# A change to a kernel

A Trainium2 kernel in Tile for eight cores. Each change is traced through the code before it is run; then its result is given, and at the end why.

## The inputs

From the reference program:

~~~python
D_MODEL = 1024
BATCH = 1
SEQ = 256
DEPTH = 2
HEAD_DIM = 64
N_HEADS = D_MODEL // HEAD_DIM
H_FOX = N_HEADS // 4
H_DSA = N_HEADS // 4
H_DIL = N_HEADS // 4
H_MOBA = N_HEADS - H_FOX - H_DSA - H_DIL
IDX_HEADS = 8
IDX_DIM = 32
DSA_TOPK = 256
DIL_PATTERNS = ((128, 1), (512, 4), (2048, 16))
MOBA_BLOCK = 256
MOBA_TOPK = 3
Q_BLOCK = 128
MOBA_Q_BLOCK = 64
D_FF = 4 * D_MODEL
ROPE_THETA = 10000.0
LN_EPS = 1e-5
DEEPNORM_ALPHA = (2.0 * DEPTH) ** 0.25
DEEPNORM_BETA = (8.0 * DEPTH) ** -0.25
ATTN_SCALE = HEAD_DIM ** -0.5
SPLIT_SIZES = (
    H_FOX * HEAD_DIM, H_FOX * HEAD_DIM, H_FOX * HEAD_DIM, H_FOX,
    H_DSA * HEAD_DIM, H_DSA * HEAD_DIM, H_DSA * HEAD_DIM,
    IDX_HEADS * IDX_DIM, IDX_DIM, IDX_HEADS,
    H_DIL * HEAD_DIM, H_DIL * HEAD_DIM, H_DIL * HEAD_DIM,
    H_MOBA * HEAD_DIM, H_MOBA * HEAD_DIM, H_MOBA * HEAD_DIM,
)
D_IN = sum(SPLIT_SIZES)
kernel_name = "hymba_style_fox_dsa_dilated_moba_trunk"
F32 = jnp.float32
def setup_float32(seed: int = 0) -> dict:
    key = jax.random.key(0)
    ks = jax.random.split(key, 11)
    nrm = jax.random.normal
    x = nrm(ks[0], (BATCH, SEQ, D_MODEL), F32)
    w_in = nrm(ks[1], (DEPTH, D_MODEL, D_IN), F32) * D_MODEL ** -0.5
    b_f = 3.0 + 0.5 * nrm(ks[2], (DEPTH, H_FOX), F32)
    w_o = nrm(ks[3], (DEPTH, D_MODEL, D_MODEL), F32) * (D_MODEL ** -0.5 * DEEPNORM_BETA)
    ln1_g = 1.0 + 0.02 * nrm(ks[4], (DEPTH, D_MODEL), F32)
    ln1_b = 0.02 * nrm(ks[5], (DEPTH, D_MODEL), F32)
    w_up = nrm(ks[6], (DEPTH, D_MODEL, D_FF), F32) * D_MODEL ** -0.5
    w_down = nrm(ks[7], (DEPTH, D_FF, D_MODEL), F32) * (D_FF ** -0.5 * DEEPNORM_BETA)
    ln2_g = 1.0 + 0.02 * nrm(ks[8], (DEPTH, D_MODEL), F32)
    ln2_b = 0.02 * nrm(ks[9], (DEPTH, D_MODEL), F32)
    return {"x": x, "w_in": w_in, "b_f": b_f, "w_o": w_o, "ln1_g": ln1_g, "ln1_b": ln1_b,
            "w_up": w_up, "w_down": w_down, "ln2_g": ln2_g, "ln2_b": ln2_b}
def setup_float32(seed=0):
    import zlib
    import numpy as np
    out = dict(_drawn_inputs(seed))
    spreads = {}
    factors = {'b_f': 27.544}
    for name, (base, spread) in spreads.items():
        noise = np.random.default_rng([zlib.crc32(name.encode()), seed]).standard_normal(out[name].shape)
        drawn = base * np.exp(spread * noise) if base else spread * noise
        out[name] = __import__('jax').numpy.asarray(drawn.astype(out[name].dtype))
    for name, factor in factors.items():
        out[name] = (out[name] * factor).astype(out[name].dtype)
    return out
def setup_inputs():
    return {k: jnp.asarray(v).astype(jnp.bfloat16) for k, v in setup_float32(0).items()}
~~~

## The kernel

This version passes the check below.

~~~python
import math
import numpy as np
import ml_dtypes
import concourse.bass as bass
from concourse import mybir
ALL = ("core_a", "core_b", "hbm")
G = [list(range(8))]
BF = mybir.dt.bfloat16
F32 = mybir.dt.float32
ACT = mybir.ActivationFunctionType
ALU = mybir.AluOpType
AX = mybir.AxisListType
NEG = -1.0e30
EPS = 1e-5
ALPHA = 4.0 ** 0.25
T = 256
D = 1024
EARLY = ["IDENT", "REPL", "SELL", "MASKH", "KCS", "SELM"]
EARLY_COLS = [128, 128, 32, 16, 256, 256]
LATE = ["COS", "SIN", "PERM"]
LATE_COLS = [256, 256, 128]
BIAS = ["CAUS", "DHI", "DLO"]
BIAS_COLS = [256, 256, 256]
FP = ["CMASK", "SELF"]
FP_COLS = [128, 128]
OWN = ["COSI", "SINI"]
OWN_COLS = [32, 32]
def _place(names, cols, which):
    out, off = {}, 0
    for n, c in zip(names, cols):
        out[n] = (which, off, off + c)
        off += c
    return out, off
P_EARLY, N_EARLY = _place(EARLY, EARLY_COLS, 0)
P_LATE, N_LATE = _place(LATE, LATE_COLS, 1)
P_FP, N_FP = _place(FP, FP_COLS, 2)
P_OWN, N_OWN = _place(OWN, OWN_COLS, 3)
P_BIAS, N_BIAS = _place(BIAS, BIAS_COLS, 4)
PLACE = {**P_EARLY, **P_LATE, **P_FP, **P_OWN, **P_BIAS}
def input_shard_spec():
    return {
        "w_up": (None, None, ALL),
        "w_down": (None, ALL, None),
    }
def _tables():
    arrs = [np.zeros((8, 128, n), np.float64) for n in (N_EARLY, N_LATE, N_FP, N_OWN, N_BIAS)]
    t = np.arange(T)
    p = np.arange(128)
    inv64 = 10000.0 ** (-np.arange(32) / 32.0)
    inv32 = 10000.0 ** (-np.arange(16) / 16.0)
    for r in range(8):
        kind = r // 2
        def b(n, rows=slice(None)):
            which, lo_, hi_ = PLACE[n]
            return arrs[which][r, rows, lo_:hi_]
        if kind == 0:
            b("COS")[:] = 1.0
        else:
            ang = inv64[p % 32][:, None] * t[None, :]
            b("COS")[:] = np.cos(ang)
            b("SIN")[:] = np.sin(ang) * np.where((p % 64) < 32, 1.0, -1.0)[:, None]
        q, k = (32 * r + p % 32)[:, None], t[None, :]
        causal = k <= q
        cnt = (causal & (q - k <= 128)) * 1 + (causal & ((q - k) % 4 == 0)) + (causal & ((q - k) % 16 == 0))
        dil = np.where(cnt > 0, np.log(np.maximum(cnt, 1)), NEG)
        hi = dil.astype(ml_dtypes.bfloat16).astype(np.float64)
        b("DHI")[:] = hi
        b("DLO")[:] = np.where(dil > -1, dil - hi, 0.0)
        b("CAUS")[:] = np.where(causal, 0.0, NEG)
        b("PERM")[p, (p // 64) * 64 + (p % 64 + 32) % 64] = 1.0
        b("IDENT")[p, p] = 1.0
        b("REPL")[p % 32, p] = 1.0
        b("SELL")[p, p % 32] = 1.0
        for g in range(2):
            b("MASKH")[p, g * 8 + 4 * g + p // 32] = 1.0
        for c in range(2):
            b("SELM")[32 * c + p % 32, 128 * c + p] = 1.0
        e = np.arange(32)
        angk = inv32[e % 16][:, None] * t[None, :]
        b("KCS", slice(0, 32))[:] = np.cos(angk)
        b("KCS", slice(32, 64))[:] = np.sin(angk) * np.where(e < 16, -1.0, 1.0)[:, None]
        rows = np.arange(64)
        kk = (rows // 32)[:, None] * 128 + np.arange(128)[None, :]
        qq = 32 * r + (rows % 32)[:, None]
        b("CMASK", slice(0, 64))[:] = np.where(kk <= qq, -kk * 1e-30, NEG)
        own = 32 * r + np.arange(32)
        ango = own[:, None] * inv32[e % 16][None, :]
        b("COSI", slice(0, 32))[:] = np.cos(ango)
        b("SINI", slice(0, 32))[:] = np.sin(ango) * np.where(e < 16, -1.0, 1.0)[None, :]
        for h in range(4):
            b("SELF")[64 + h, 32 * h:32 * h + 32] = 1.0
    return arrs[0].astype(ml_dtypes.bfloat16), arrs[1].astype(ml_dtypes.bfloat16), \
        arrs[2].astype(np.float32), arrs[3].astype(np.float32), arrs[4].astype(ml_dtypes.bfloat16)
def kernel(tc, ins, outs):
    nc = tc.nc
    tabs = [nc.inline_tensor(a, name=f"tab{i}") for i, a in enumerate(_tables())]
    pid = nc.partition_id()
    x_d = ins["x"].rearrange("a t d -> (a t) d")
    w_in, w_o, w_up, w_dn = ins["w_in"], ins["w_o"], ins["w_up"], ins["w_down"]
    kind = pid // 2
    par = pid % 2
    off_q = kind * 768 + ((kind + 3) // 4) * 4 + (kind // 2) * 296 + par * 128
    with tc.sbuf_pool(name="w", bufs=1) as wp, tc.sbuf_pool(name="act", bufs=1) as ap, \
            tc.sbuf_pool(name="one", bufs=1) as one, tc.psum_pool(name="ps", bufs=7) as pp, \
            tc.psum_pool(name="warm", bufs=1) as pw, \
            tc.manual_schedule(engines={mybir.EngineType.PE, mybir.EngineType.SP, mybir.EngineType.DVE, mybir.EngineType.Activation}):
        def ps(dt=F32):
            return pp.tile([128, 512 if dt == F32 else 1024], dt, tag="ps", name="ps")
        def after(dma, inst):
            if inst is not None:
                tc.add_manual_dep(dma.ins, inst.ins.name,
                                  mybir.DependencyInfo(mybir.DependencyClass.Sync, mybir.DependencyReason.DATA),
                                  reason="load window")
        W = [{}, {}]
        def load_qkv(l, nms, gate=None):
            wl = w_in[l].rearrange("(o p) c -> p o c", p=128)
            for nm in nms:
                W[l][nm] = wp.tile([128, 8, 128], BF, name=f"w{nm}{l}")
                after(nc.sync.dma_start(out=W[l][nm][:], in_=wl[:, :, bass.ds(off_q + "qkv".index(nm) * 256, 128)]), gate)
        def load_proj(l, gate=None):
            d = W[l]
            wl = w_in[l].rearrange("(o p) c -> p o c", p=128)
            d["idx"] = wp.tile([128, 8, 296], BF, name=f"widx{l}")
            d["kif"] = wp.tile([128, 8, 68], BF, name=f"wkif{l}")
            after(nc.sync.dma_start(out=d["idx"][:], in_=wl[:, :, 1540:1836]), gate)
            d["fa"] = wp.tile([128, 8, 4], BF, name=f"wfa{l}")
            if l == 1:
                nc.sync.dma_start(out=d["fa"][:], in_=wl[:, :, 768:772])
            nc.gpsimd.tensor_copy(d["kif"][:, :, 0:32], d["idx"][:, :, 256:288])
            nc.gpsimd.tensor_copy(d["kif"][:, :, 32:48], d["idx"][:, :, 272:288])
            nc.gpsimd.tensor_copy(d["kif"][:, :, 48:64], d["idx"][:, :, 256:272])
            if l == 1:
                join_fa(1)
        def join_fa(l):
            nc.gpsimd.tensor_copy(W[l]["kif"][:, :, 64:68], W[l]["fa"][:])
        def load_mat(l, nm, src, n, c, pieces, gate=None, part=None):
            if nm not in W[l]:
                W[l][nm] = wp.tile([128, n, c], BF, name=f"w{nm}{l}")
            t = W[l][nm]
            src = src.rearrange("(o p) c -> p o c", p=128)
            step = n // pieces
            for i in part if part is not None else range(pieces):
                sl = slice(i * step, (i + 1) * step)
                after(nc.sync.dma_start(out=t[:, sl, :], in_=src[:, sl, :]), gate)
        xown_r = one.tile([32, D], BF, name="xown_r")
        nc.sync.dma_start(out=xown_r[:], in_=x_d[bass.ds(pid * 32, 32), :])
        tb_s = []
        for nm, n, dt_ in (("ce", N_EARLY, BF), ("cl", N_LATE, BF), ("cf", N_FP, F32), ("ci", N_OWN, F32), ("cb", N_BIAS, BF)):
            tb_s.append(one.tile([128, n], dt_, name=nm))
        def load_tab(eng, i, rows=128):
            eng.dma_start(out=tb_s[i][0:rows, :], in_=tabs[i][bass.ds(pid, 1), 0:rows, :].rearrange("a p c -> (a p) c"))
        nc.vector.memset(tb_s[2][:], 0.0)
        load_tab(nc.scalar, 0)
        load_proj(0)
        xrow = one.tile([128, 2, D], BF, name="xrow")
        nc.sync.dma_start(out=xrow[:, 1, :], in_=x_d[128:256, :])
        load_qkv(0, "k")
        load_tab(nc.sync, 1)
        load_qkv(0, "q")
        load_qkv(0, "v")
        load_tab(nc.sync, 4, 32)
        nc.scalar.dma_start(out=xrow[:, 0, :], in_=x_d[0:128, :])
        load_tab(nc.scalar, 3, 32)
        nc.scalar.dma_start(out=W[0]["fa"][:], in_=w_in[0].rearrange("(o p) c -> p o c", p=128)[:, :, 768:772])
        join_fa(0)
        nc.scalar.preload_act_table_set("natural_log_exp_and_others")
        load_tab(nc.scalar, 2, 68)
        H = slice(64, 68)
        bfb = one.tile([128, 2], BF, name="bfb")
        nc.gpsimd.dma_start(out=bfb[H, :], in_=ins["b_f"].rearrange("l c -> c l"))
        vecs = one.tile([64, 128], BF, name="vecs")
        for i, nm in enumerate(("ln1_g", "ln1_b", "ln2_g", "ln2_b")):
            nc.gpsimd.dma_start(out=vecs[16 * i:16 * i + 16, :], in_=ins[nm].rearrange("l (o p) -> (l o) p", p=128))
        load_mat(0, "o", w_o[0], 8, D, 8, part=(4, 5))
        brow = one.tile([64, 2, 256], BF, name="brow")
        for j in range(2):
            nc.gpsimd.dma_start(out=brow[32 * j:32 * j + 32], in_=ins["ln2_b"][1:2, :].rearrange("l (i j d) -> l j i d", i=2, j=2)[:, j].to_broadcast([32, 2, 256]))
        def C(n, rows=slice(None)):
            which, lo, hi = PLACE[n]
            return tb_s[which][rows, lo:hi]
        R32 = slice(0, 32)
        R64 = slice(0, 64)
        ident = C("IDENT")
        onesr = one.tile([128, T], F32, name="onesr")
        nc.vector.memset(onesr[:], 1.0)
        fr = one.tile([128, T], F32, name="fr")
        fl = one.tile([128, T], F32, name="fl")
        fs = one.tile([128, T], F32, name="fs")
        nc.gpsimd.memset(fs[:], 0.0)
        tri = one.tile([128, T], F32, name="tri")
        nc.gpsimd.affine_select(out=tri[:], in_=onesr[:], pattern=[[1, T]], compare_op=ALU.is_ge, fill=0.0,
                                base=0, channel_multiplier=-1)
        qs = []
        for l in range(2):
            qs_l = one.tile([128, 8, 2, 32], BF, name=f"qs{l}")
            nc.gpsimd.memset(qs_l[:], 0.0)
            qs.append(qs_l)
        onesd = one.tile([128, 128], BF, name="onesd")
        nc.gpsimd.memset(onesd[:], 1.0 / D)
        aid = one.tile([128, 128], BF, name="aid")
        nc.gpsimd.tensor_scalar(aid[:], ident, ALPHA, None, ALU.mult)
        filler = one.tile([128, 512], BF, name="filler")
        nc.vector.memset(filler[:], 0.0)
        def warm(n, cols=512):
            wt = pw.tile([128, 512], F32, tag="warm", name="wt")
            mms = [nc.tensor.matmul(wt[:, 0:cols], filler[:, 0:128], filler[:, 0:cols], start=True, stop=True) for _ in range(n)]
            return mms[-1]
        warm(9)
        xo = []
        for i in range(2):
            tp = ps(BF)
            for o in range(4):
                oo = 4 * i + o
                nc.tensor.transpose(tp[:, 32 * o:32 * o + 32], xown_r[:, 128 * oo:128 * oo + 128], ident[0:32, 0:32])
            xo_i = one.tile([128, 4, 32], BF, name=f"xo_in{i}")
            nc.vector.tensor_copy(xo_i[:].rearrange("p o t -> p (o t)"), tp[:, 0:128])
            xo.append(xo_i)
        xT = []
        for i in range(2):
            xT_i = one.tile([128, 8, 4, 32], BF, name=f"xT_in{i}")
            xT.append(xT_i)
        def transpose_x(s):
            for i in range(2):
                tp = ps(BF)
                for o in range(4):
                    oo = 4 * i + o
                    nc.tensor.transpose(tp[:, 128 * o:128 * o + 128], xrow[:, s, 128 * oo:128 * oo + 128], ident)
                dst = xT[i][:, 4 * s:4 * s + 4, :, :].rearrange("p r o t -> p o r t")
                src = tp[:, 0:512].rearrange("p (o r t) -> p o r t", o=4, r=4)
                (nc.vector.tensor_copy if i == 0 else nc.scalar.copy)(dst, src)
        gb = one.tile([128, 4, 2, 8], F32, name="gb")
        gbb = one.tile([128, 2, 8], BF, name="gbb")
        bff = one.tile([128, 2], F32, name="bff")
        nbff = one.tile([128, 2], F32, name="nbff")
        def prep_vectors():
            gbp = ps(BF)
            nc.tensor.transpose(gbp[:, 0:64], vecs[:], ident[0:64, 0:64])
            nc.vector.tensor_copy(gb[:].rearrange("p a l o -> p (a l o)"), gbp[:, 0:64])
            nc.gpsimd.tensor_copy(gbb[:], gb[:, 1])
        stream = [0]
        def exchange(dst, src, **kw):
            stream[0] += 1
            with tc.collective(replica_groups=G, shared_outs=[dst[:]], sems=1, stream=f"s{stream[0]}") as cc:
                (recv,) = cc.sems
                inc = cc.remote_dma_broadcast_einops(dst[:], src[:], remote_sem=recv, **kw)
                cc.wait_inc(recv, inc, acquire=[dst[:]])
        def gather_x(halves, nm):
            out = []
            for i in range(2):
                full = one.tile([128, 8, 4, 32], BF, name=f"{nm}{i}")
                exchange(full, halves[i], repeat="R p o t -> S p R o t")
                out.append(full)
            return out
        def flat(t):
            return t[:].rearrange("p o t -> p (o t)")
        def layer_norm(parts, l, which, nm):
            z = ap.tile([128, 8, 32], BF, name="z")
            sq = ap.tile([128, 8, 32], BF, name="sq")
            for i, (bank, lo, hi) in enumerate(parts):
                src = bank[:, 0:32 * (hi - lo)].rearrange("p (o t) -> p o t", t=32)
                if i == 0:
                    nc.vector.tensor_copy(z[:, lo:hi], src)
                    nc.vector.tensor_tensor(sq[:, lo:hi], z[:, lo:hi], z[:, lo:hi], ALU.mult)
                else:
                    nc.scalar.copy(z[:, lo:hi], src)
                    nc.scalar.activation(sq[:, lo:hi], src, ACT.Square)
            st, st2 = ps(), ps()
            if which == 0:
                warm(1)
            for o in range(8):
                nc.tensor.matmul(st[:, 0:32], onesd[:], z[:, o, :], start=(o == 0), stop=(o == 7))
            for o in range(8):
                mm = nc.tensor.matmul(st2[:, 0:32], onesd[:], sq[:, o, :], start=(o == 0), stop=(o == 7))
            sh = [128, 4, 32]
            ms = ap.tile([128, 32], F32, name="ms")
            m2 = ap.tile([128, 32], F32, name="m2")
            nc.scalar.activation(m2[:], st[:, 0:32], ACT.Square)
            nc.scalar.copy(ms[:], st[:, 0:32])
            var = ap.tile([128, 32], F32, name="var")
            lv = ap.tile([128, 32], F32, name="lv")
            rs = ap.tile([128, 32], F32, name="rs")
            zc, zg, xn, full = [], [], [], []
            fold = which == 0
            last = which == 1 and l == 1
            for i in range(2):
                zc.append(ap.tile(sh, F32, name=f"zc{i}"))
                zg.append(ap.tile(sh, BF if last else F32, name=f"zg{i}"))
                xn.append(one.tile(sh, BF, name=f"{nm}{i}"))
            def center(eng, i):
                eng.tensor_tensor(zc[i][:], z[:, 4 * i:4 * i + 4], ms[:].unsqueeze(1).to_broadcast(sh), ALU.subtract)
            def gain(eng, i):
                gi = gb[:, 2 * which, l, 4 * i:4 * i + 4]
                eng.tensor_tensor(zg[i][:], zc[i][:], gi.unsqueeze(2).to_broadcast(sh), ALU.mult)
            def shift(eng, dst, src, i):
                bi = gb[:, 2 * which + 1, l, 4 * i:4 * i + 4]
                eng.tensor_tensor(dst[:], src[:], bi.unsqueeze(2).to_broadcast(sh), ALU.add)
            center(nc.gpsimd, 1)
            gain(nc.gpsimd, 1)
            nc.vector.scalar_tensor_tensor(var[:], st2[:, 0:32], EPS, m2[:], ALU.add, ALU.subtract)
            center(nc.vector, 0)
            nc.scalar.activation(lv[:], var[:], ACT.Ln)
            gain(nc.vector, 0)
            if last:
                nc.scalar.activation(rs[:], lv[:], ACT.Exp, scale=-0.5)
                rsT = ap.tile([64, 32], F32, name="rsT")
                nc.vector.transpose(rsT[:], rs[R64, :])
                warm(4)
                return zg, rsT
            nc.scalar.activation(rs[:], lv[:], ACT.Exp, scale=-0.5)
            rb_ = rs[:].unsqueeze(1).to_broadcast(sh)
            if fold:
                for i in range(2):
                    nc.vector.tensor_tensor(xn[i][:], zg[i][:], rb_, ALU.mult)
                for i in range(2):
                    full.append(one.tile(sh, BF, name=f"{nm}b{i}"))
                    shift(nc.gpsimd, full[i], xn[i], i)
            else:
                zr = [ap.tile(sh, F32, name=f"zr{i}") for i in range(2)]
                for i in range(2):
                    nc.vector.tensor_tensor(zr[i][:], zg[i][:], rb_, ALU.mult)
                    shift(nc.vector, xn[i], zr[i], i)
            warm(6)
            return xn, full
        o_gate = None
        for l in range(2):
            w = W[l]
            ip, wip = ps(), ps()
            for o in range(8):
                mm = nc.tensor.matmul(ip[0:32, 0:256], xo[o // 4][:, o % 4, :],
                                      w["idx"][:, o, 0:256], start=(o == 0), stop=(o == 7))
                nc.tensor.matmul(wip[0:32, 0:8], xo[o // 4][:, o % 4, :], w["idx"][:, o, 288:296], start=(o == 0), stop=(o == 7))
                fmm = mm if o == 0 else fmm
            if l == 1:
                load_mat(1, "o", w_o[1], 8, D, 8, gate=fmm, part=(4, 5, 6, 7, 0))
                warm(1)
            wi = ap.tile([32, 8], BF, name="wi")
            nc.scalar.copy(wi[:], wip[0:32, 0:8])
            s3 = [32, 8, 32]
            s4 = [32, 8, 2, 16]
            ra = ap.tile(s3, F32, name="ra")
            rb = ap.tile(s4, F32, name="rb")
            qi3 = ip[0:32, 0:256].rearrange("p (h e) -> p h e", h=8)
            qi4 = ip[0:32, 0:256].rearrange("p (h g e) -> p h g e", h=8, g=2)
            if l == 0:
                transpose_x(0)
                transpose_x(1)
            nc.vector.tensor_tensor(ra[:], qi3, C("COSI", R32).unsqueeze(1).to_broadcast(s3), ALU.mult)
            sn = C("SINI", R32).rearrange("p (g e) -> p g e", g=2)
            nc.vector.tensor_tensor(rb[:], qi4[:, :, ::-1, :], sn.unsqueeze(1).to_broadcast(s4), ALU.mult)
            wp_ = ps()
            nc.tensor.matmul(wp_[:, 0:8], C("REPL", R32), wi[:], start=True, stop=True)
            wm = ap.tile([128, 2, 8], F32, name="wm")
            nc.vector.tensor_tensor(wm[:], C("MASKH").rearrange("p (g h) -> p g h", g=2),
                                    wp_[:, 0:8].unsqueeze(1).to_broadcast([128, 2, 8]), ALU.mult)
            qir = ap.tile(s3, BF, name="qir")
            nc.vector.tensor_tensor(qir[:], ra[:], rb[:].rearrange("p h g e -> p h (g e)"), ALU.add)
            wc = ap.tile([128, 2], F32, name="wc")
            nc.vector.tensor_reduce(wc[:], wm[:], AX.X, ALU.add)
            qiT = ap.tile([64, 256], BF, name="qiT")
            nc.vector.transpose(qiT[0:32, :], qir[:].rearrange("p h e -> p (h e)"))
            nc.scalar.copy(qiT[32:64, :], qiT[0:32, :])
            def project(nm, out, part=range(8)):
                mms = [nc.tensor.matmul(out, w[nm][:, o, :], xT[o // 4][:, :, o % 4, :], start=(o == 0), stop=(o == 7)) for o in part]
                return mms[len(mms) // 2]
            kp = ps()
            project("kif", kp[0:68, 0:256])
            kk = ap.tile([64, 256], BF, name="kk")
            nc.vector.tensor_tensor(kk[:], kp[R64, 0:256], C("KCS", R64), ALU.mult)
            Lw = ap.tile([128, 2, 32], BF, name="Lw")
            for g in range(2):
                nc.vector.tensor_scalar(Lw[:, g, :], C("SELL"), wc[:, g:g + 1], None, ALU.mult)
            fn = ap.tile([128, 256], F32, name="fn")
            def rope(nm):
                p_ = ps()
                a1 = ap.tile([128, 256], BF, name=nm + "a1")
                a2 = ap.tile([128, 256], BF, name=nm + "a2")
                def proj(part):
                    project(nm, p_[:, 0:256], part)
                def cos():
                    nc.vector.tensor_tensor(a1[:], p_[:, 0:256], C("COS"), ALU.mult)
                def sin():
                    nc.vector.tensor_tensor(a2[:], p_[:, 0:256], C("SIN"), ALU.mult)
                pb = ap.tile([128, 256], BF, name=nm + "pb")
                def copy():
                    nc.scalar.copy(pb[:], p_[:, 0:256])
                def cos_copy():
                    nc.vector.tensor_tensor(a1[:], pb[:], C("COS"), ALU.mult)
                def sin_copy():
                    nc.vector.tensor_tensor(a2[:], pb[:], C("SIN"), ALU.mult)
                def join():
                    r_ = ps()
                    nc.tensor.matmul(r_[:, 0:256], ident, a1[:], start=True, stop=False)
                    nc.tensor.matmul(r_[:, 0:256], C("PERM"), a2[:], start=False, stop=True)
                    return r_
                return (proj, cos, sin, join) if nm == "k" else (proj, copy, cos_copy, sin_copy, join)
            kown = one.tile([128, 256], BF, name=f"kown{l}")
            kall = one.tile([128, 8, 256], BF, name=f"kall{l}")
            qall = one.tile([128, 8, 2, 32], BF, name=f"qall{l}")
            vown = one.tile([128, 2, 128], BF, name=f"vown{l}")
            vall = one.tile([128, 8, 2, 128], BF, name=f"vall{l}")
            def send_k(rk):
                nc.scalar.copy(kown[:], rk[:, 0:256])
                exchange(kall, kown, repeat="R p k -> S p R k")
            def send_q(rq):
                for j in range(2):
                    hs = slice(64 * j, 64 * j + 64)
                    nc.scalar.mul(qs[l][hs, :, j, :], rq[hs, 0:256].rearrange("p (r t) -> p r t", r=8), 0.125)
                exchange(qall, qs[l], rearrange="R p S j t -> S p R j t")
            vT = ap.tile([128, 256], BF, name="vT")
            def project_v():
                vp = ps()
                return vp, project("v", vp[:, 0:256])
            def send_v(vp):
                nc.scalar.copy(vT[:], vp[:, 0:256])
                vtp = ps(BF)
                for c in range(2):
                    mm = nc.tensor.transpose(vtp[:, 128 * c:128 * c + 128], vT[:, 128 * c:128 * c + 128], ident)
                nc.scalar.copy(vown[:].rearrange("p s e -> p (s e)"), vtp[:, 0:256])
                exchange(vall, vown, repeat="R p c e -> S p R c e")
                return mm
            rel = ap.tile([128, 2, 256], BF, name="rel")
            isps = [ps(), ps()]
            def index_scores():
                for g in range(2):
                    nc.tensor.matmul(isps[g][:, 0:256], qiT[:, 128 * g:128 * g + 128], kk[:], start=True, stop=True)
            def index_relu():
                nc.scalar.activation(rel[:, 0, :], isps[0][:, 0:256], ACT.Relu)
                nc.vector.tensor_scalar(rel[:, 1, :], isps[1][:, 0:256], 0.0, None, ALU.max)
            fe = ap.tile([128, 256], F32, name="fe")
            lfe = ap.tile([128, 2, 128], F32, name="lfe")
            def forget_gate():
                if l == 0:
                    nc.scalar.copy(bff[H, :], bfb[H, :])
                    nc.scalar.mul(nbff[H, :], bfb[H, :], -1.0)
                nc.scalar.activation(fn[H, :], kp[H, 0:256], ACT.Abs, bias=bff[H, l:l + 1])
                nc.scalar.activation(fr[H, :], kp[H, 0:256], ACT.Relu, bias=nbff[H, l:l + 1], scale=-1.0)
            def forget():
                nc.scalar.activation(fe[H, :], fn[H, :], ACT.Exp, scale=-1.0)
                nc.scalar.activation(fl[H, :], fe[H, :], ACT.Ln, bias=1.0)
                nc.gpsimd.tensor_tensor(fs[H, :], fr[H, :], fl[H, :], ALU.add)
            def forget_rows():
                lp = ps()
                for c in range(2):
                    mm = nc.tensor.matmul(lp[:, 128 * c:128 * c + 128], fs[:, 128 * c:128 * c + 128], C("SELF"), start=True, stop=True)
                nc.scalar.copy(lfe[:].rearrange("p c q -> p (c q)"), lp[:, 0:256])
                return mm
            sc = ap.tile([64, 128], F32, name="sc")
            scp = ps()
            def index_sum_mm():
                for c in range(2):
                    for g in range(2):
                        nc.tensor.matmul(scp[32 * c:32 * c + 32, 0:128], Lw[:, g, :], rel[:, g, 128 * c:128 * c + 128],
                                         start=(g == 0), stop=(g == 1))
            def index_sum_add():
                nc.vector.tensor_tensor(sc[:], scp[0:64, 0:128], C("CMASK", R64), ALU.add)
            def index_sum():
                index_sum_mm()
                index_sum_add()
            top = ap.tile([64, 64], F32, name="top")
            wk = ap.tile([64, 128], F32, name="wk")
            def top_max(i):
                nc.vector.max(top[:, 8 * i:8 * i + 8], (sc if i == 0 else wk)[:])
            def top_drop(i):
                nc.vector.match_replace(wk[:], top[:, 8 * i:8 * i + 8], (sc if i == 0 else wk)[:], -3.0e38)
            def top_rounds(lo, hi):
                for i in range(lo, hi):
                    top_max(i)
                    top_drop(i)
            msk = ap.tile([64, 128], BF, name="msk")
            def threshold(steps):
                tb = ap.tile([64, 64], F32, name="tb")
                nc.vector.tensor_copy(tb[0:32, :], top[32:64, ::-1])
                steps[0]()
                nc.vector.tensor_copy(tb[32:64, :], top[0:32, ::-1])
                steps[1]()
                tm = ap.tile([64, 64], F32, name="tm")
                nc.vector.tensor_tensor(tm[:], top[:], tb[:], ALU.max)
                steps[2]()
                thr = ap.tile([64, 1], F32, name="thr")
                nc.vector.tensor_reduce(thr[:], tm[:], AX.X, ALU.min)
                nc.vector.tensor_scalar(msk[:], sc[:], thr[:, 0:1], NEG, ALU.is_lt, ALU.mult)
                steps[3]()
            S = {}
            def biases():
                for kd in (2, 3, 1, 0):
                    bank = ps()
                    S[kd] = bank[:, 0:256]
                    nc.tensor.matmul(S[kd], C("REPL", R32), C("DHI" if kd == 2 else "CAUS", R32), start=True, stop=False, skip_group_check=True)
                    if kd == 2:
                        nc.tensor.matmul(S[kd], C("REPL", R32), C("DLO", R32), start=False, stop=False, skip_group_check=True)
            lo4, hi4 = range(4), range(4, 8)
            kproj, kcos, ksin, kjoin = rope("k")
            qproj, qcopy, qcos, qsin, qjoin = rope("q")
            if l == 0:
                kproj(lo4)
                index_scores()
                index_relu()
                kproj(hi4)
                index_sum_mm()
                kcos()
                index_sum_add()
                ksin()
                forget_gate()
                forget()
                qproj(lo4)
                rk = kjoin()
                qproj(hi4)
                send_k(rk)
                qcopy()
                top_max(0)
                top_drop(0)
                top_max(1)
                top_drop(1)
                qcos()
                top_max(2)
                qsin()
                top_drop(2)
                vp, pmm = project_v()
                send_q(qjoin())
                fmm = forget_rows()
                biases()
                vmm = send_v(vp)
                top_rounds(3, 6)
                prep_vectors()
            else:
                kproj(range(6))
                index_scores()
                index_relu()
                kproj(range(6, 8))
                qproj(range(2))
                index_sum_mm()
                kcos()
                index_sum_add()
                ksin()
                forget_gate()
                forget()
                qproj(range(2, 6))
                rk = kjoin()
                qproj(range(6, 8))
                send_k(rk)
                qcopy()
                top_max(0)
                top_drop(0)
                top_max(1)
                top_drop(1)
                qcos()
                top_max(2)
                qsin()
                top_drop(2)
                vp, pmm = project_v()
                send_q(qjoin())
                fmm = forget_rows()
                biases()
                vmm = send_v(vp)
                top_rounds(3, 5)
            if l == 0:
                load_mat(0, "o", w_o[0], 8, D, 8, gate=pmm, part=(6,))
                load_mat(0, "o", w_o[0], 8, D, 8, gate=fmm, part=(7,))
                load_mat(0, "o", w_o[0], 8, D, 8, gate=vmm, part=(0, 1, 2, 3))
            for kd in (2, 3, 0, 1):
                if kd == 0:
                    nc.tensor.matmul(S[0], lfe[:, 0, :], tri[:], start=False, stop=False, skip_group_check=True)
                    nc.tensor.matmul(S[0][:, 128:256], lfe[:, 1, :], tri[:, 0:128], start=False, stop=False, skip_group_check=True)
                for i in range(2):
                    r = 2 * kd + i
                    mm = nc.tensor.matmul(S[kd][64 * i:64 * i + 64, :], qall[:, r].rearrange("p j t -> p (j t)"), kall[:, r, :],
                                          start=False, stop=(kd != 1), skip_group_check=True)
                    if kd == 2 and i == 0:
                        smm = mm
            if l == 1:
                load_mat(1, "o", w_o[1], 8, D, 8, gate=smm, part=(1, 2, 3))
            load_mat(l, "up", w_up[l], 8, 512, 2, gate=smm)
            load_mat(l, "dn", w_dn[l], 4, D, 4, gate=smm, part=(0,))
            warm(2 + l)
            nms, pes, sms, ris, pns, pTs, tps = {}, {}, {}, {}, {}, {}, {}
            for kd in range(4):
                nms[kd] = ap.tile([128, 1], F32, name=f"nm{kd}")
                pes[kd] = ap.tile([128, 256], BF, name=f"pe{kd}")
                sms[kd] = ap.tile([128, 1], F32, name=f"sm{kd}")
                ris[kd] = ap.tile([128, 1], F32, name=f"ri{kd}")
                pns[kd] = ap.tile([128, 256], BF, name=f"pn{kd}")
                pTs[kd] = ap.tile([128, 2, 128], BF, name=f"pT{kd}")
            def row_max(kd):
                nc.vector.tensor_reduce(nms[kd][:], S[kd], AX.X, ALU.max, negate=True)
                nc.scalar.activation(pes[kd][:], S[kd], ACT.Exp, bias=nms[kd][:], accum_out=sms[kd][:])
            def invert(kd):
                nc.vector.reciprocal(ris[kd][:], sms[kd][:])
            def normalize(kd):
                nc.vector.tensor_scalar(pns[kd][:], pes[kd][:], ris[kd][:], None, ALU.mult)
            def transpose_p(kd):
                tps[kd] = ps(BF)
                for c in range(2):
                    nc.tensor.transpose(tps[kd][:, 128 * c:128 * c + 128], pns[kd][:, 128 * c:128 * c + 128], ident)
            def evac_p(kd):
                copy = nc.vector.tensor_copy if kd < 2 else nc.scalar.copy
                copy(pTs[kd][:].rearrange("p c q -> p (c q)"), tps[kd][:, 0:256])
            def values(kd, out, first):
                for i in range(2):
                    for j in range(2):
                        hs = slice(64 * j, 64 * j + 64)
                        for c in range(2):
                            nc.tensor.matmul(out[hs, 32 * (first + i):32 * (first + i) + 32], vall[:, 2 * kd + i, c, hs],
                                             pTs[kd][:, c, 32 * (2 * i + j):32 * (2 * i + j) + 32],
                                             start=(c == 0), stop=(c == 1), skip_group_check=True)
            oT = ap.tile([128, 8, 32], BF, name="oT")
            def mask_scores():
                for c in range(2):
                    nc.tensor.matmul(S[1][:, 128 * c:128 * c + 128], C("SELM", R64)[:, 128 * c:128 * c + 128], msk[:],
                                     start=False, stop=(c == 1), skip_group_check=True)
            if l == 1:
                top_rounds(5, 6)
            top_max(6)
            if l == 0:
                top_drop(6)
                row_max(2)
                top_max(7)
                row_max(3)
            else:
                row_max(2)
                top_drop(6)
                row_max(3)
                top_max(7)
            invert(2)
            op2, op3 = ps(), ps()
            def after_merge():
                invert(3)
                normalize(2)
            threshold([lambda: None, lambda: None, after_merge, lambda: None])
            transpose_p(2)
            evac_p(2)
            row_max(0)
            normalize(3)
            mask_scores()
            values(2, op2, 0)
            transpose_p(3)
            row_max(1)
            evac_p(3)
            nc.vector.tensor_copy(oT[:, 0:2].rearrange("p r t -> p (r t)"), op2[:, 0:64])
            invert(0)
            normalize(0)
            banks = [ps(), ps()]
            for i in range(2):
                nc.tensor.matmul(banks[i][:, 0:128], aid[:], flat(xo[i]), start=True, stop=False, skip_group_check=True)
            warm(1, 256)
            def out_proj(i, slots):
                for s, r in slots:
                    for o in range(4):
                        oo = 4 * i + o
                        nc.tensor.matmul(banks[i][:, 32 * o:32 * o + 32], w["o"][:, r, 128 * oo:128 * oo + 128], oT[:, s, :],
                                         start=False, stop=(s == 7), skip_group_check=True)
            slots = ((0, 4), (1, 5), (2, 6), (3, 7), (4, 0), (5, 1))
            out_proj(0, slots[:2])
            pns[1] = pes[1]
            transpose_p(1)
            transpose_p(0)
            nc.vector.reciprocal(ris[1][:], sms[1][:])
            evac_p(1)
            evac_p(0)
            out_proj(1, slots[:2])
            values(3, op3, 0)
            nc.vector.tensor_copy(oT[:, 2:4].rearrange("p r t -> p (r t)"), op3[:, 0:64])
            dg = ap.tile([128, 128], F32, name="dg")
            nc.scalar.activation(dg[:], ident, ACT.Copy, scale=ris[1][:])
            rbp = ps()
            dv = dg[:].rearrange("p (i j q) -> p i j q", i=2, j=2)
            for j in range(2):
                nc.tensor.matmul(rbp[64 * j:64 * j + 64, 0:64], onesr[:, 0:64], dv[:, :, j, :], start=True, stop=True)
            rb1 = ap.tile([128, 64], F32, name="rb1")
            nc.scalar.copy(rb1[:], rbp[:, 0:64])
            opd = ps()
            values(1, opd, 0)
            op0 = ps()
            values(0, op0, 0)
            nc.scalar.copy(oT[:, 4:6].rearrange("p r t -> p (r t)"), op0[:, 0:64])
            nc.vector.tensor_tensor(oT[:, 6:8].rearrange("p r t -> p (r t)"), opd[:, 0:64], rb1[:], ALU.mult)
            for i in range(2):
                out_proj(i, slots[2:4])
            for i in range(2):
                out_proj(i, slots[4:])
            for i in range(2):
                out_proj(i, ((6, 2), (7, 3)))
            xs1, xo1 = layer_norm([(banks[0], 0, 4), (banks[1], 4, 8)], l, 0, f"xo1_{l}")
            cp = ps()
            for ft in range(4):
                for o in range(8):
                    nc.tensor.matmul(cp[:, ft:ft + 1], w["up"][:, o, 128 * ft:128 * ft + 128], gbb[:, l, o:o + 1],
                                     start=(o == 0), stop=(o == 7), skip_group_check=True)
            cu = ap.tile([128, 4], F32, name="cu")
            x1T = gather_x(xs1, f"x1T{l}")
            nc.scalar.copy(cu[:], cp[:, 0:4])
            wm_ = warm(2)
            load_mat(l, "dn", w_dn[l], 4, D, 4, gate=wm_, part=(1, 2, 3))
            if l == 1:
                bcol = one.tile([64, 2, 256], BF, name="bcol")
                nc.vector.tensor_copy(bcol[:], brow[:])
            if l == 0:
                load_proj(1)
                load_qkv(1, "k")
            hT = one.tile([128, 4, 256], BF, name=f"hT{l}")
            ups = [ps() for _ in range(4)]
            for i in range(2):
                for ft in range(4):
                    for o in range(4):
                        mm = nc.tensor.matmul(ups[ft][:, 0:256], w["up"][:, 4 * i + o, 128 * ft:128 * ft + 128], x1T[i][:, :, o, :],
                                              start=(i == 0 and o == 0), stop=(i == 1 and o == 3))
            for ft in range(4):
                rl = ap.tile([128, 256], F32, name="rl", bufs=2)
                nc.scalar.activation(rl[:], ups[ft][:, 0:256], ACT.Relu, bias=cu[:, ft:ft + 1])
                nc.vector.scalar_tensor_tensor(hT[:, ft, :], ups[ft][:, 0:256], cu[:, ft:ft + 1], rl[:], ALU.add, ALU.mult)
            yR = []
            pieces = ((0, 4), (4, 6), (6, 8))
            for lo, hi in pieces:
                n = hi - lo
                yS = one.tile([128, 8, n, 32], BF, name=f"yS{lo}{l}")
                dps = [ps() for _ in range(n)]
                for fp in range(2):
                    for j in range(n):
                        o = lo + j
                        for ft in (2 * fp, 2 * fp + 1):
                            mm = nc.tensor.matmul(dps[j][:, 0:256], w["dn"][:, ft, 128 * o:128 * o + 128], hT[:, ft, :],
                                             start=(ft == 0), stop=(ft == 3))
                for j in range(n):
                    dst = yS[:, :, j, :]
                    src = dps[j][:, 0:256].rearrange("p (s t) -> p s t", s=8)
                    if j % 2 == 1:
                        nc.scalar.copy(dst, src)
                    else:
                        nc.vector.tensor_copy(dst, src)
                yR_h = one.tile([128, 8, n, 32], BF, name=f"yR{lo}{l}")
                exchange(yR_h, yS, rearrange="R p S o t -> S p R o t")
                yR.append(yR_h)
            banks = [ps() for _ in pieces]
            for i, (lo, hi) in enumerate(pieces):
                xr = xo1[lo // 4][:, lo % 4:lo % 4 + hi - lo]
                nc.tensor.matmul(banks[i][:, 0:32 * (hi - lo)], aid[:], xr.rearrange("p o t -> p (o t)"), start=True, stop=False)
            for i, (lo, hi) in enumerate(pieces):
                if i != 1:
                    wm_ = warm(2)
                    if l == 0 and i == 0:
                        load_qkv(1, "qv", gate=wm_)
                for r in range(8):
                    nc.tensor.matmul(banks[i][:, 0:32 * (hi - lo)], ident, yR[i][:, r].rearrange("p o t -> p (o t)"), start=False, stop=(r == 7))
            xo, mm = layer_norm([(banks[i], lo, hi) for i, (lo, hi) in enumerate(pieces)], l, 1, f"xo2_{l}")
            if l == 0:
                xT = gather_x(xo, "xT1_")
        tpf, fins = [], []
        for i in range(2):
            tp = ps(BF)
            for o in range(4):
                j = o // 2
                nc.tensor.transpose(tp[32 * j:32 * j + 32, 128 * (o % 2):128 * (o % 2) + 128], xo[i][:, o, :], ident)
            tpf.append(tp)
            fin = one.tile([64, 256], BF, name=f"fin{i}")
            nc.vector.scalar_tensor_tensor(fin[:], tpf[i][0:64, 0:256], mm[:, 0:1], bcol[:, i, :], ALU.mult, ALU.add)
            fins.append(fin)
        dst = outs[0].rearrange("a (r t) (i j d) -> i j t (a r) d", t=32, i=2, j=2)
        for i in range(2):
            fin = fins[i]
            fall = one.tile([64, 8, 256], BF, name=f"fall{i}")
            exchange(fall, fin, repeat="R p d -> S p R d")
            for j in range(2):
                eng = nc.sync if j == 0 else nc.scalar
                eng.dma_start(out=dst[i, j], in_=fall[32 * j:32 * j + 32])
~~~

## The check

Each version is built for the chip and then run in the instruction-level simulator with its race detector on. The run must end, and the outputs must be finite and agree with the reference within bounds. A version can fail by a data race, a semaphore race, a deadlock, NaN or inf, wrong values, a read of memory that it has not written, or a refusal by the build. The simulator fills memory that was never written with NaN and refuses most reads of bytes that still belong to an earlier tile. Tile gives a tile its slot at its first write; tiles of one tag take their slots in the order in which the code first writes them, while other ready work may be reordered; a deadlock over slots is found when the kernel is built.

## Change 1, to the kernel above

~~~diff
--- before.py
+++ after.py
@@ -17,8 +17,8 @@
 D = 1024
 EARLY = ["IDENT", "REPL", "SELL", "MASKH", "KCS", "SELM"]
 EARLY_COLS = [128, 128, 32, 16, 256, 256]
-LATE = ["COS", "SIN", "PERM"]
-LATE_COLS = [256, 256, 128]
+LATE = ["COS", "SIN", "PERM", "KCSO"]
+LATE_COLS = [256, 256, 128, 32]
 BIAS = ["CAUS", "DHI", "DLO"]
 BIAS_COLS = [256, 256, 256]
 FP = ["CMASK", "SELF"]
@@ -84,9 +84,11 @@
         qq = 32 * r + (rows % 32)[:, None]
         b("CMASK", slice(0, 64))[:] = np.where(kk <= qq, -kk * 1e-30, NEG)
         own = 32 * r + np.arange(32)
+        b("KCSO", slice(0, 64))[:] = b("KCS", slice(0, 64))[:, own]
         ango = own[:, None] * inv32[e % 16][None, :]
-        b("COSI", slice(0, 32))[:] = np.cos(ango)
-        b("SINI", slice(0, 32))[:] = np.sin(ango) * np.where(e < 16, -1.0, 1.0)[None, :]
+        for h in range(2):
+            b("COSI", slice(32 * h, 32 * h + 32))[:] = np.cos(ango)
+            b("SINI", slice(32 * h, 32 * h + 32))[:] = np.sin(ango) * np.where(e < 16, -1.0, 1.0)[None, :]
         for h in range(4):
             b("SELF")[64 + h, 32 * h:32 * h + 32] = 1.0
     return arrs[0].astype(ml_dtypes.bfloat16), arrs[1].astype(ml_dtypes.bfloat16), \
@@ -160,7 +162,7 @@
         load_qkv(0, "v")
         load_tab(nc.sync, 4, 32)
         nc.scalar.dma_start(out=xrow[:, 0, :], in_=x_d[0:128, :])
-        load_tab(nc.scalar, 3, 32)
+        load_tab(nc.scalar, 3, 64)
         nc.scalar.dma_start(out=W[0]["fa"][:], in_=w_in[0].rearrange("(o p) c -> p o c", p=128)[:, :, 768:772])
         join_fa(0)
         nc.scalar.preload_act_table_set("natural_log_exp_and_others")
@@ -325,57 +327,83 @@
         for l in range(2):
             w = W[l]
             ip, wip = ps(), ps()
-            for o in range(8):
-                mm = nc.tensor.matmul(ip[0:32, 0:256], xo[o // 4][:, o % 4, :],
-                                      w["idx"][:, o, 0:256], start=(o == 0), stop=(o == 7))
-                nc.tensor.matmul(wip[0:32, 0:8], xo[o // 4][:, o % 4, :], w["idx"][:, o, 288:296], start=(o == 0), stop=(o == 7))
-                fmm = mm if o == 0 else fmm
-            if l == 1:
-                load_mat(1, "o", w_o[1], 8, D, 8, gate=fmm, part=(4, 5, 6, 7, 0))
+            P = 32 * (l + 1)
+            kkx = None
+            if l == 0:
+                for o in range(8):
+                    nc.tensor.matmul(ip[0:32, 0:256], xo[o // 4][:, o % 4, :], w["idx"][:, o, 0:256], start=(o == 0), stop=(o == 7))
+                    nc.tensor.matmul(wip[0:32, 0:8], xo[o // 4][:, o % 4, :], w["idx"][:, o, 288:296], start=(o == 0), stop=(o == 7))
+            else:
+                kio = ps()
+                kko = one.tile([68, 32], F32, name="kko")
+                kkx = one.tile([68, 8, 32], F32, name="kkx")
+                nc.gpsimd.memset(kko[:], 0.0)
+                for h in range(2):
+                    for o in range(4 * h, 4 * h + 4):
+                        xo_o = xo[h][:, o % 4, :]
+                        nc.tensor.matmul(kio[0:68, 0:32], w["kif"][:, o, :], xo_o, start=(o == 0), stop=(o == 7))
+                    for o in range(4 * h, 4 * h + 4):
+                        for c in range(2):
+                            nc.tensor.matmul(ip[32 * c:32 * c + 32, 0:256], xo[h][:, o % 4, :], w["idx"][:, o, 0:256],
+                                             start=(o == 0), stop=(o == 7), skip_group_check=True)
+                nc.vector.tensor_tensor(kko[0:64, 0:16].bitcast(BF), kio[0:64, 0:32], C("KCSO", R64), ALU.mult)
+                nc.scalar.copy(kko[H, :], kio[H, 0:32])
+                exchange(kkx, kko, repeat="R p t -> S p R t")
+                for o in range(8):
+                    nc.tensor.matmul(wip[0:32, 0:8], xo[o // 4][:, o % 4, :], w["idx"][:, o, 288:296], start=(o == 0), stop=(o == 7))
                 warm(1)
             wi = ap.tile([32, 8], BF, name="wi")
             nc.scalar.copy(wi[:], wip[0:32, 0:8])
-            s3 = [32, 8, 32]
-            s4 = [32, 8, 2, 16]
-            ra = ap.tile(s3, F32, name="ra")
-            rb = ap.tile(s4, F32, name="rb")
-            qi3 = ip[0:32, 0:256].rearrange("p (h e) -> p h e", h=8)
-            qi4 = ip[0:32, 0:256].rearrange("p (h g e) -> p h g e", h=8, g=2)
+            s3 = [P, 8, 32]
+            s4 = [P, 8, 2, 16]
+            ra = ap.tile([64, 8, 32], F32, name="ra")[0:P]
+            rb = ap.tile([64, 8, 2, 16], F32, name="rb")[0:P]
+            qi3 = ip[0:P, 0:256].rearrange("p (h e) -> p h e", h=8)
+            qi4 = ip[0:P, 0:256].rearrange("p (h g e) -> p h g e", h=8, g=2)
             if l == 0:
                 transpose_x(0)
                 transpose_x(1)
-            nc.vector.tensor_tensor(ra[:], qi3, C("COSI", R32).unsqueeze(1).to_broadcast(s3), ALU.mult)
-            sn = C("SINI", R32).rearrange("p (g e) -> p g e", g=2)
-            nc.vector.tensor_tensor(rb[:], qi4[:, :, ::-1, :], sn.unsqueeze(1).to_broadcast(s4), ALU.mult)
+            nc.vector.tensor_tensor(ra, qi3, C("COSI", slice(0, P)).unsqueeze(1).to_broadcast(s3), ALU.mult)
+            sn = C("SINI", slice(0, P)).rearrange("p (g e) -> p g e", g=2)
+            nc.vector.tensor_tensor(rb, qi4[:, :, ::-1, :], sn.unsqueeze(1).to_broadcast(s4), ALU.mult)
             wp_ = ps()
             nc.tensor.matmul(wp_[:, 0:8], C("REPL", R32), wi[:], start=True, stop=True)
             wm = ap.tile([128, 2, 8], F32, name="wm")
             nc.vector.tensor_tensor(wm[:], C("MASKH").rearrange("p (g h) -> p g h", g=2),
                                     wp_[:, 0:8].unsqueeze(1).to_broadcast([128, 2, 8]), ALU.mult)
-            qir = ap.tile(s3, BF, name="qir")
-            nc.vector.tensor_tensor(qir[:], ra[:], rb[:].rearrange("p h g e -> p h (g e)"), ALU.add)
+            qir = ap.tile([64, 8, 32], BF, name="qir")[0:P]
+            nc.vector.tensor_tensor(qir, ra, rb.rearrange("p h g e -> p h (g e)"), ALU.add)
             wc = ap.tile([128, 2], F32, name="wc")
             nc.vector.tensor_reduce(wc[:], wm[:], AX.X, ALU.add)
             qiT = ap.tile([64, 256], BF, name="qiT")
-            nc.vector.transpose(qiT[0:32, :], qir[:].rearrange("p h e -> p (h e)"))
-            nc.scalar.copy(qiT[32:64, :], qiT[0:32, :])
+            nc.vector.transpose(qiT[0:P, :], qir.rearrange("p h e -> p (h e)"))
+            if l == 0:
+                nc.scalar.copy(qiT[32:64, :], qiT[0:32, :])
             def project(nm, out, part=range(8)):
                 mms = [nc.tensor.matmul(out, w[nm][:, o, :], xT[o // 4][:, :, o % 4, :], start=(o == 0), stop=(o == 7)) for o in part]
                 return mms[len(mms) // 2]
-            kp = ps()
-            project("kif", kp[0:68, 0:256])
-            kk = ap.tile([64, 256], BF, name="kk")
-            nc.vector.tensor_tensor(kk[:], kp[R64, 0:256], C("KCS", R64), ALU.mult)
+            if l == 0:
+                kp = ps()
+                project("kif", kp[0:68, 0:256])
+                kk_t = ap.tile([64, 256], BF, name="kk")
+                nc.vector.tensor_tensor(kk_t[:], kp[R64, 0:256], C("KCS", R64), ALU.mult)
+                kk, zf = kk_t[:], kp[H, 0:256]
+            else:
+                kk = kkx[R64].bitcast(BF)[:, :, 0:32]
+                zf = kkx[H]
             Lw = ap.tile([128, 2, 32], BF, name="Lw")
             for g in range(2):
-                nc.vector.tensor_scalar(Lw[:, g, :], C("SELL"), wc[:, g:g + 1], None, ALU.mult)
+                if l == 0:
+                    nc.vector.tensor_scalar(Lw[:, g, :], C("SELL"), wc[:, g:g + 1], None, ALU.mult)
+                else:
+                    nc.scalar.activation(Lw[:, g, :], C("SELL"), ACT.Copy, scale=wc[:, g:g + 1])
             fn = ap.tile([128, 256], F32, name="fn")
             def rope(nm):
                 p_ = ps()
                 a1 = ap.tile([128, 256], BF, name=nm + "a1")
                 a2 = ap.tile([128, 256], BF, name=nm + "a2")
                 def proj(part):
-                    project(nm, p_[:, 0:256], part)
+                    return project(nm, p_[:, 0:256], part)
                 def cos():
                     nc.vector.tensor_tensor(a1[:], p_[:, 0:256], C("COS"), ALU.mult)
                 def sin():
@@ -422,7 +450,7 @@
             isps = [ps(), ps()]
             def index_scores():
                 for g in range(2):
-                    nc.tensor.matmul(isps[g][:, 0:256], qiT[:, 128 * g:128 * g + 128], kk[:], start=True, stop=True)
+                    nc.tensor.matmul(isps[g][:, 0:256], qiT[:, 128 * g:128 * g + 128], kk, start=True, stop=True)
             def index_relu():
                 nc.scalar.activation(rel[:, 0, :], isps[0][:, 0:256], ACT.Relu)
                 nc.vector.tensor_scalar(rel[:, 1, :], isps[1][:, 0:256], 0.0, None, ALU.max)
@@ -432,8 +460,9 @@
                 if l == 0:
                     nc.scalar.copy(bff[H, :], bfb[H, :])
                     nc.scalar.mul(nbff[H, :], bfb[H, :], -1.0)
-                nc.scalar.activation(fn[H, :], kp[H, 0:256], ACT.Abs, bias=bff[H, l:l + 1])
-                nc.scalar.activation(fr[H, :], kp[H, 0:256], ACT.Relu, bias=nbff[H, l:l + 1], scale=-1.0)
+                d3 = (lambda t: t[H, :].rearrange("p (r t) -> p r t", r=8)) if l else (lambda t: t[H, :])
+                nc.scalar.activation(d3(fn), zf, ACT.Abs, bias=bff[H, l:l + 1])
+                nc.scalar.activation(d3(fr), zf, ACT.Relu, bias=nbff[H, l:l + 1], scale=-1.0)
             def forget():
                 nc.scalar.activation(fe[H, :], fn[H, :], ACT.Exp, scale=-1.0)
                 nc.scalar.activation(fl[H, :], fe[H, :], ACT.Ln, bias=1.0)
@@ -523,21 +552,21 @@
                 top_rounds(3, 6)
                 prep_vectors()
             else:
-                kproj(range(6))
+                lm = kproj(lo4)
+                load_mat(1, "o", w_o[1], 8, D, 8, gate=lm, part=(4, 5, 6, 7))
+                kproj(hi4)
                 index_scores()
+                kcos()
                 index_relu()
-                kproj(range(6, 8))
-                qproj(range(2))
+                qproj(lo4)
                 index_sum_mm()
-                kcos()
+                ksin()
                 index_sum_add()
-                ksin()
+                rk = kjoin()
+                qproj(hi4)
+                send_k(rk)
                 forget_gate()
                 forget()
-                qproj(range(2, 6))
-                rk = kjoin()
-                qproj(range(6, 8))
-                send_k(rk)
                 qcopy()
                 top_max(0)
                 top_drop(0)
@@ -568,7 +597,7 @@
                     if kd == 2 and i == 0:
                         smm = mm
             if l == 1:
-                load_mat(1, "o", w_o[1], 8, D, 8, gate=smm, part=(1, 2, 3))
+                load_mat(1, "o", w_o[1], 8, D, 8, gate=smm, part=(0, 1, 2, 3))
             load_mat(l, "up", w_up[l], 8, 512, 2, gate=smm)
             load_mat(l, "dn", w_dn[l], 4, D, 4, gate=smm, part=(0,))
             warm(2 + l)
~~~

### Trace

1. The hunks in order.
 - Tables: `KCSO` (32 columns) joins LATE, so N_LATE is 672. `COSI` and `SINI` fill rows 0:64, and `load_tab(nc.scalar, 3, 64)` loads 64 rows.
 - Layer 1 start: new PSUM tile `kio` (tag ps), SBUF tiles `kko` [68,32] and `kkx` [68,8,32], both F32, one more exchange, and `ip` computed on 64 rows as two column tiles.
 - `ra`, `rb`, `qir` become 64-row tiles sliced to `[0:P]`. The ACT duplicate of `qiT` stays only for l=0.
 - `kp` and the tile named `kk` exist only at l=0. At l=1, `kk` and `zf` are views of `kkx`.
 - `Lw` moves to ACT at l=1. `proj` returns its matmul. `forget_gate` reads `zf`.
 - The layer 1 order changes. The w_o pieces for layer 1 become (4,5,6,7) and then (0,1,2,3).

2. Tables. Is `KCS` filled before `KCSO` copies from it? The `KCS` assignments stand above `CMASK`, and `KCSO` comes after `own`. Column t of `KCSO` on core r is `KCS` column 32r+t, in rows 0:64. Both are stored as bf16. Table 1 is loaded with all 128 rows, so rows 0:64 of `KCSO` are present. Table 3 is read up to row P=64 at l=1, and 64 rows are loaded and filled.

3. `kio`. Matmul o=0 has start and o=7 has stop. With h=0 it runs o=0..3 and with h=1 o=4..7, so `xo[h][:, o % 4, :]` is the right chunk. Output `kio[0:68, 0:32]` has M=68 from `kif` and N=32. The `ip` matmuls come between, but in another bank, so their start flags cannot clear bits of `kio`. All 68 columns of `kif` are written at l=1: 0:64 by three Pool copies, 64:68 by `join_fa(1)`.

4. `ip` on two quadrants. c=0 writes rows 0:32 and c=1 rows 32:64, each with start at o=0. Does the second start destroy the first? The Trainium skill's PSUM page states that the zero region is bank by 32-partition quadrant, so the groups are independent. Both matmuls contract over all 128 rows, so they are not different row tiles. Each half ends up holding the same own-token queries.

5. `kko` initialisation. Pool memsets all 68 rows by 32 words. DVE then writes `kko[0:64, 0:16].bitcast(BF)`, 16 words seen as 32 bf16, matching the [64,32] operands. ACT writes rows 64:68, all 32 words. Words 16:32 of rows 0:64 stay zero, so the exchange sends no unwritten byte. The three writers touch one tile and Tile orders memset before both. A bf16 pair viewed as fp32 takes its exponent from the upper bf16, which is finite, so no NaN pattern arises.

6. Engine legality there. The DVE multiply has one PSUM input and one SBUF input, writing bf16 to SBUF. ACT reads `kio` in quadrant 2 while DVE reads quadrants 0 and 1, which cannot collide.

7. The exchange. `repeat="R p t -> S p R t"` has the form of the `kall` one: source [68,32], destination [68,8,32]. Row count 68 is new, where earlier exchanges used 128 or 64. Is 68 refused? It is not a multiple of 16; the skill's rule about 16 rows is for transposing DMAs, and ordinary copies of 100 or 127 rows are described as merely using fewer engines. The remote builder's own check is not printed. `kkx` is allocated once in pool `one` with no earlier user, so an early arrival from a peer overwrites nothing. Readers come after `wait_inc(... acquire=[dst[:]])`, on its own stream.

8. View of `kkx`. `kkx[R64].bitcast(BF)` is [64,8,64]; `[:, :, 0:32]` takes the first 64 bytes of each 128-byte block, exactly the bytes the DVE wrote. As moving operand it has 8×32=256 columns, and `project` already feeds a three-dimensional moving operand to a 256-column output. Token order is 32R+t, as before. `zf` is [4,8,32] in F32, and `d3(fn)`, `d3(fr)` match that shape.

9. The transpose at P=64. Does a [64,256] transpose move blocks across partitions? The Vector page describes independently transposed 32×32 blocks, and `rsT` already relies on a [64,32] to [64,32] form with blocks in place. So `qiT[32+e, 32h+t] = qir[32+t, 32h+e]`, the duplicate formerly made by ACT. Removing the copy leaves rows 32:64 written by DVE. At l=0 `transpose(qiT[0:32])` and the copy remain.

10. Names. `ra`, `rb`, `qir` are now APs and every use drops the `[:]`. Their allocated shape is the same in both layers. `kk` as an AP is used without `[:]` in `index_scores`. `kp` is not read at l=1. `fmm` is set later by `forget_rows()` before its use. `lm` comes from `kproj(lo4)`, whose `proj` now returns.

11. `Lw` on ACT: Copy with a [128,1] fp32 scale and bf16 output, the same form as `dg`. It waits for `wc` from DVE, which needs nothing later from ACT: `wi`'s copy precedes it on ACT.

12. PSUM slots at l=1, seven available. First writes: `kio`, `ip`, `wip` (3), then `wp_` (4). All four have their readers before `kproj`. Then p_k, isps0, isps1 (3); the relus free isps; p_q and `scp` make p_k, p_q, scp (3); then r_k (4). `kp` no longer stays alive. From `qcopy` the order is unchanged, so the tail is no fuller than before.

13. Engine order cycles. PE: kproj, index_scores, qproj lo4, index_sum_mm, kjoin, qproj hi4. DVE: kcos, relu half, ksin, sum add. ACT: relu half, `kown` copy, gate. index_sum_mm needs the two relus and `Lw`, and kjoin needs ksin; each of these lies earlier in code. All cores send `kko` before needing `kkx`, so there is no cross-core cycle. The SP load gated on `lm` waits for a matmul whose weights were issued earlier on SP.

14. w_o coverage: pieces 4,5,6,7 and 0,1,2,3 make all eight exactly once, before `out_proj` reads them through tracked deps.

15. Forecast. No fault was found. The riskiest new access is the 68-row exchange with its bf16 view; `nc.gpsimd.memset(kko[:], 0.0)` together with `acquire=[dst[:]]` closes unwritten and unordered reads. What remains is an unprinted check in the remote builder or in `bitcast`. The forecast is a pass.

Verdict before the run: it passes the check (chance of passing: 79 in 100).

### Result

The version passed the check.

## Why change 1 passed

A near version produced NaN or inf:

~~~text
concourse.bass_interp.WorkerFailure: Worker process crashed during simulation: 1 (exit code 1), 6 (exit code 1)
Worker 1 raised bass_rust.NonfiniteError: kko_978 has 1 nan elements, 0.022977941176470586%
(The other workers' errors are in this exception's `raised`, and on stderr.)
~~~

From that version to this one:

~~~diff
--- before.py
+++ after.py
@@ -336,6 +336,6 @@
             else:
                 kio = ps()
-                kko = one.tile([68, 64], BF, name="kko")
-                kkx = one.tile([68, 8, 64], BF, name="kkx")
+                kko = one.tile([68, 32], F32, name="kko")
+                kkx = one.tile([68, 8, 32], F32, name="kkx")
                 nc.gpsimd.memset(kko[:], 0.0)
                 for h in range(2):
@@ -347,6 +347,6 @@
                             nc.tensor.matmul(ip[32 * c:32 * c + 32, 0:256], xo[h][:, o % 4, :], w["idx"][:, o, 0:256],
                                              start=(o == 0), stop=(o == 7), skip_group_check=True)
-                nc.vector.tensor_tensor(kko[0:64, 0:32], kio[0:64, 0:32], C("KCSO", R64), ALU.mult)
-                nc.scalar.copy(kko[H, :].bitcast(F32), kio[H, 0:32])
+                nc.vector.tensor_tensor(kko[0:64, 0:16].bitcast(BF), kio[0:64, 0:32], C("KCSO", R64), ALU.mult)
+                nc.scalar.copy(kko[H, :], kio[H, 0:32])
                 exchange(kkx, kko, repeat="R p t -> S p R t")
                 for o in range(8):
@@ -390,6 +390,6 @@
                 kk, zf = kk_t[:], kp[H, 0:256]
             else:
-                kk = kkx[R64, :, 0:32]
-                zf = kkx[H].bitcast(F32)
+                kk = kkx[R64].bitcast(BF)[:, :, 0:32]
+                zf = kkx[H]
             Lw = ap.tile([128, 2, 32], BF, name="Lw")
             for g in range(2):
~~~

The riskiest access is `kko`, one buffer holding two formats: bf16 keys in rows 0:64 and fp32 forget-gate values in rows 64:68. The simulator's message reports "nan elements" of `kko_978`, and the check reads elements in the dtype of the view through which an operand is read; the exchange reads `src[:]` without a bitcast, so here that is the tile's declared type.

In the near version `kko` was `[68, 64], BF` and the gate row was written through `kko[H, :].bitcast(F32)`. Each fp32 word then counted as two bf16 elements. Its low half holds ordinary mantissa bits, which can spell a bf16 NaN. The count fits: 68 × 64 = 4352 elements, and 1/4352 is 0.02297794%. That the element lay in rows 64:68 is likely; the message names no row. Only workers 1 and 6 are reported, which suits data-dependent bits.

`kko = one.tile([68, 32], F32, name="kko")` turns this round. The gate rows are true fp32. A bf16 pair seen as fp32 takes sign and exponent from its upper half, so finite keys give finite words, and words 16:32 are zero from the memset. The read `kkx[R64].bitcast(BF)[:, :, 0:32]` recovers the same bytes. This bit-layout rule comes from the formats, the trigger from the message. The real values were finite in both versions, so the near failure concerns the check. A chip run is not run.

The trace in hindsight. The forecast was right. Step 5 decided it: a bf16 pair viewed as fp32 "takes its exponent from the upper bf16, which is finite"; the near version failed on the converse, fp32 words read as bf16 halves.

Step 11 is false in "bf16 output, the same form as `dg`": `dg` is declared `ap.tile([128, 128], F32, name="dg")`, so its output is fp32; only `Lw` is bf16.

The pass settles, for build and simulator, the doubts left in steps 7 and 15: the 68-row exchange and the `bitcast` view are accepted. Step 7 rested on the remote builder's check, which is not printed.

To carry over. When one tile carries both bf16 and fp32 rows and is read whole without a bitcast, declare it fp32 and bitcast the bf16 part: finite bf16 pairs stay finite as fp32, while halves of fp32 words can read as bf16 NaN and trip the simulator's check.
